# A change to a kernel

A Trainium2 kernel in raw Bass. Each change is traced through the code before it is run; then its result is given, and at the end why.

## The inputs

From the reference program:

~~~python
D_MODEL = 1024
BATCH = 1
SEQ = 2048
DEPTH = 2
CHUNK = 64
D_MIX = D_MODEL
N_GROUPS = 4
GROUP_W = D_MIX // N_GROUPS
HEAD_DIM = 64
N_HEADS_G = GROUP_W // HEAD_DIM
FOX_BLOCK = 128
SWA_WINDOW = 128
SWA_CHUNKS = SWA_WINDOW // CHUNK
SWA_KV_HEADS = 2
KV_W = SWA_KV_HEADS * HEAD_DIM
RWKV_LORA = 64
RWKV_PRE = 3 * GROUP_W + 2 * RWKV_LORA
CONV_WIDTH = 3
ROPE_THETA = 10000.0
EPS = 1e-6
RWKV_LN_EPS = 64e-5
IN_COLS = (GROUP_W, GROUP_W, GROUP_W, N_HEADS_G, GROUP_W,
           RWKV_PRE, GROUP_W,
           GROUP_W, KV_W, KV_W, GROUP_W,
           GROUP_W, GROUP_W, GROUP_W, GROUP_W)
D_IN = 3 * GROUP_W + N_HEADS_G + GROUP_W + RWKV_PRE + GROUP_W + GROUP_W + 2 * KV_W + GROUP_W + 4 * GROUP_W
kernel_name = "hybrid_fox_rwkv7_swa_shortconv_trunk"
_drawn_inputs = setup_inputs
def setup_inputs(seed: int = 0) -> dict:
    key = jax.random.key(seed)
    ks = jax.random.split(key, 24)
    f32 = jnp.float32
    L = DEPTH
    def nrm(k, shape, scale):
        return jax.random.normal(k, shape, f32) * scale
    return {
        "x": nrm(ks[0], (BATCH, SEQ, D_MODEL), 1.0),
        "norm_g": 1.0 + nrm(ks[1], (L, D_MODEL), 0.02),
        "w_in": nrm(ks[2], (L, D_MODEL, D_IN), D_MODEL ** -0.5),
        "fox_b_f": 2.0 + nrm(ks[3], (L, N_HEADS_G), 0.5),
        "fox_q_norm": 1.0 + nrm(ks[4], (L, HEAD_DIM), 0.02),
        "fox_k_norm": 1.0 + nrm(ks[5], (L, HEAD_DIM), 0.02),
        "rwkv_mu": jax.random.uniform(ks[6], (L, RWKV_PRE), f32),
        "rwkv_w0": -3.0 + nrm(ks[7], (L, GROUP_W), 0.5),
        "rwkv_w_up": nrm(ks[8], (L, RWKV_LORA, GROUP_W), 0.1 * RWKV_LORA ** -0.5),
        "rwkv_a0": nrm(ks[9], (L, GROUP_W), 0.1),
        "rwkv_a_up": nrm(ks[10], (L, RWKV_LORA, GROUP_W), 0.5 * RWKV_LORA ** -0.5),
        "rwkv_k_k": 0.85 + nrm(ks[11], (L, GROUP_W), 0.05),
        "rwkv_k_a": 1.0 + nrm(ks[12], (L, GROUP_W), 0.05),
        "rwkv_r_k": nrm(ks[13], (L, N_HEADS_G, HEAD_DIM), 0.1),
        "rwkv_ln_g": 1.0 + nrm(ks[14], (L, GROUP_W), 0.02),
        "rwkv_ln_b": nrm(ks[15], (L, GROUP_W), 0.02),
        "swa_sinks": nrm(ks[16], (L, N_HEADS_G), 0.5),
        "swa_q_norm": 1.0 + nrm(ks[17], (L, HEAD_DIM), 0.02),
        "swa_k_norm": 1.0 + nrm(ks[18], (L, HEAD_DIM), 0.02),
        "conv_w": nrm(ks[19], (L, CONV_WIDTH, GROUP_W), CONV_WIDTH ** -0.5),
        "w_out": nrm(ks[20], (L, D_MIX, D_MODEL), D_MIX ** -0.5),
    }
def setup_inputs(seed=0):
    import zlib
    import numpy as np
    out = dict(_drawn_inputs(seed))
    spreads = {}
    factors = {'fox_q_norm': 8.0,
     'fox_k_norm': 8.0,
     'rwkv_w_up': 8.0,
     'rwkv_a0': 3.029,
     'rwkv_k_k': 4.39,
     'rwkv_ln_g': 7.222,
     'rwkv_ln_b': 6.724,
     'swa_sinks': 8.0,
     'swa_q_norm': 8.0,
     'swa_k_norm': 8.0}
    for name, (base, spread) in spreads.items():
        noise = np.random.default_rng([zlib.crc32(name.encode()), seed]).standard_normal(out[name].shape)
        drawn = base * np.exp(spread * noise) if base else spread * noise
        out[name] = __import__('jax').numpy.asarray(drawn.astype(out[name].dtype))
    for name, factor in factors.items():
        out[name] = (out[name] * factor).astype(out[name].dtype)
    return out
~~~

## The kernel

This version passes the check below. Parts that the changes do not touch are left out, as marked.

~~~python
import concourse.bass as bass
from concourse import mybir
from contextlib import ExitStack
import numpy as np
F32 = mybir.dt.float32
F32R = mybir.dt.float32r
BF16 = mybir.dt.bfloat16
ALU = mybir.AluOpType
ACT = mybir.ActivationFunctionType
AX = mybir.AxisListType
L, T, DM = 2, 2048, 1024
GW, HD, NH = 256, 64, 4
DIN = 3972
KC = DM // 128
TB = 512
# ... lines 16 to 18 left out
CH = 64
# ... lines 20 to 23 left out
C_GN, C_CW, C_SINK, C_BF, NPAR = 29, 36, 42, 46, 47
# ... lines 25 to 29 left out
class Phase:
# ... lines 31 to 37 left out
    def sb(self, n, shape, dt=F32):
        return self.ctx.enter_context(self.nc.sbuf_tensor(f"{self.name}_{n}", shape, dt))
    def ps(self, n, shape, dt=F32):
        return self.ctx.enter_context(self.nc.psum_tensor(f"{self.name}_{n}", shape, dt))
    def sem(self, n):
        self.sems.append(self.nc.alloc_semaphore(f"{self.name}_{n}"))
# ... lines 44 to 47 left out
class Projector:
# ... lines 49 to 68 left out
    def act_split(self, act, q, m=128):
# ... lines 70 to 73 left out
        self.nc.scalar.activation(self.w_hi[q][:, :, 0:m], self.raw[:, :, 0:m], ACT.Copy).then_inc(self.whi_rdy, 1)
# ... lines 75 to 79 left out
    def pe_tile(self, pe, q, m=128, par=None, frees=0):
        M = self.nc.tensor.matmul
# ... lines 82 to 107 left out
    def sp_store(self, sp, r, b, m=128, par=None):
# ... lines 109 to 112 left out
def phase_project(nc, l, x, w_in, par, consts, projT, h_hi, h_lo):
    with ExitStack() as ctx:
        P = Phase(nc, ctx, f"pj{l}")
        two = range(2)
        pars, ident = P.sb("pars", [128, NPAR]), P.sb("ident", [128, 128])
        NX, NG, BT = 4, 3, TB // 128
# ... lines 119 to 125 left out
        names = ("c_in", "c_rdy", "z_st", "r_rdy", "x_rdy", "pt_rdy", "hg_rdy", "hi_rdy", "lo_rdy")
# ... lines 127 to 139 left out
        def _(sp):
# ... lines 141 to 145 left out
            sp.dma_start(ident[:], consts[:, 0:128]).then_inc(s["c_in"], 16)
# ... lines 147 to 169 left out
        def _(act):
            A = nc.scalar.activation
# ... lines 172 to 176 left out
            for t in range(NT + 2):
                if t < NT:
                    act.wait_ge(x_in[t % NX], 16 * (t // NX + 1))
                    A(sq[:], xb[t % NX][:], ACT.Square, accum_out=ms[:, t:t + 1])
                    act.drain()
                    A(rst[:, t:t + 1], ms[:, t:t + 1], ACT.Ln, bias=eps[:], scale=1.0 / DM)
                    act.drain()
                    A(rst[:, t:t + 1], rst[:, t:t + 1], ACT.Exp, scale=-0.5).then_inc(s["r_rdy"], 1)
                if t > 1:
                    act.wait_ge(s["hg_rdy"], t - 1)
                    A(h_hi[:, :, (t - 2) * 128:(t - 1) * 128], hg[(t - 2) % NG][:], ACT.Copy).then_inc(s["hi_rdy"], 1)
# ... lines 188 to 212 left out
        def _(pe):
            pe.wait_ge(s["c_in"], 32)
            def turn(t):
                pe.wait_ge(s["x_rdy"], t + 1)
                if t > 1:
                    pe.wait_ge(s["hg_rdy"], t - 1)
                for k in range(KC):
                    ins = nc.tensor.transpose(pt[t % 2][:, k, :], xb[t % NX][:, k * 128:(k + 1) * 128], ident[:])
# ... lines 221 to 238 left out
        def _(v):
# ... lines 240 to 245 left out
            for t in range(NT + 3):
                if t < NT:
                    v.wait_ge(s["r_rdy"], t + 1)
                    V.tensor_scalar(xb[t % NX][:], xb[t % NX][:], rst[:, t:t + 1], None, ALU.mult).then_inc(s["x_rdy"], 1)
# ... lines 250 to 265 left out
assert sum(n for _, n in PREP_FILL) == sum(n for _, n in SCAN_FILL) == 3 * KC * NB
def units_done(plan, stage):
    unit, before = 3 * KC, 0
# ... lines 269 to 272 left out
def phase_rwkv_prep(nc, l, projT, par, lora, consts, rw, pend, w_in, h_hi, h_lo):
    with ExitStack() as ctx:
        P = Phase(nc, ctx, f"rp{l}")
        two = range(2)
# ... lines 277 to 402 left out
        def _(act):
            A = nc.scalar.activation
            C = nc.scalar.copy
# ... lines 406 to 409 left out
            def body(i, q, row, follows):
# ... lines 411 to 414 left out
                A(th, xs[0:64, 6, :], ACT.Tanh).then_inc(s["th_rdy"], 1)
# ... lines 416 to 418 left out
                for p in two:
                    A(lw[:, p, :], pw[:, p, :], ACT.Tanh, bias=half[:, C_W0 + p:C_W0 + p + 1], scale=0.5)
                for p in two:
                    ins = A(ta2[:, p, :], pa[:, p, :], ACT.Tanh, bias=half[:, C_A0 + p:C_A0 + p + 1], scale=0.5)
# ... lines 423 to 426 left out
                A(pi[:], cum[:], ACT.Exp, scale=-1.0)
                A(pq[:], cmp_[:], ACT.Exp)
                A(pp[:], cum[:], ACT.Exp).then_inc(s["exp_rdy"], 1)
                act.wait_ge(s["mx_rdy"], 1)
                act.sem_inc(s["mx_rdy"], -1)
                A(nrm, nrm, ACT.Ln)
                act.drain()
                A(nrm, nrm, ACT.Exp, scale=-0.5).then_inc(s["nrm_rdy"], 1)
# ... lines 435 to 446 left out
        def _(pe):
            M = nc.tensor.matmul
# ... lines 449 to 476 left out
def phase_rwkv_scan(nc, l, rw, pend, consts, masks, mixT, w_in, projT, h_hi, h_lo):
    with ExitStack() as ctx:
        P = Phase(nc, ctx, f"rs{l}")
        two = range(2)
        half = [slice(0, 64), slice(64, 128)]
        ident = P.sb("ident", [128, 128])
# ... lines 483 to 515 left out
        def _(sp):
            sp.dma_start(ident[:], consts[:, 0:128]).then_inc(s["c_in"], 16)
# ... lines 518 to 548 left out
        def _(pe):
            pe.wait_ge(s["c_in"], 112)
            pe.wait_ge(s["i_ok"], 1)
            M, Tr = nc.tensor.matmul, nc.tensor.transpose
# ... lines 553 to 563 left out
            def body(t, row, e):
# ... lines 565 to 573 left out
                for j in range(4):
                    for p in two:
                        ins = Tr(bk[:, 3 + j // 2, (2 * (j % 2) + p) * 128:(2 * (j % 2) + p + 1) * 128], nat[e][:, j, p, :], ident[:])
# ... lines 577 to 616 left out
                for c, rdy, done, f in ((0, "s2_d", "s_m", "c0"), (1, "s_d", "s2_m", "c1")):
# ... lines 618 to 627 left out
                    ins.then_inc(s[done], 1)
                    fill(f)
                take(pe, s["yn_d"])
                for p in two:
                    ins = Tr(bk[:, 3, p * 128:(p + 1) * 128], yq[:, 2 * p:2 * p + 2, :], ident[:])
# ... lines 633 to 636 left out
        def _(v):
# ... lines 638 to 647 left out
            def body(t, row, e):
# ... lines 649 to 687 left out
                V.tensor_reduce(ym[:, :, 0], yt[:], AX.X, ALU.add)
                v.drain()
                V.scalar_tensor_tensor(yc[:], ym[:].to_broadcast([128, NH, 64]), -1.0 / HD, yt[:], ALU.mult, ALU.add)
# ... lines 691 to 693 left out
                V.tensor_reduce(yv[:, :, 0], yq[:], AX.X, ALU.add)
                v.drain()
                V.tensor_scalar(yv[:], yv[:], 1.0 / HD, LN_EPS, ALU.mult, ALU.add)
# ... lines 697 to 702 left out
        def _(act):
# ... lines 704 to 707 left out
            C, A = nc.scalar.copy, nc.scalar.activation
# ... lines 709 to 712 left out
            def body(t, nxt, e):
# ... lines 714 to 753 left out
                A(yv[:], yv[:], ACT.Ln)
                act.drain()
                A(yv[:], yv[:], ACT.Exp, scale=-0.5)
# ... lines 757 to 767 left out
def phase_head_norm(nc, l, projT, par, consts, rope, fa):
    with ExitStack() as ctx:
        P = Phase(nc, ctx, f"hn{l}")
        tiles = [(r * 128, False) for r in range(4)] + [(R_SQ + r * 128, True) for r in range(3)]
        NX, NR = len(tiles), 2 * len(tiles)
# ... lines 773 to 775 left out
        gather, spread = P.sb("gather", [128, NX, NR]), P.sb("spread", [NR, NX, 128])
# ... lines 777 to 780 left out
        rs, sw = P.sb("rs", [NR, T]), P.sb("sw", [128, T])
# ... lines 782 to 789 left out
        def _(sp):
# ... lines 791 to 793 left out
            sp.dma_start(spread[:], consts[0:NR, C_SPREAD:NCONST].rearrange("p (j c) -> p j c", j=NX)).then_inc(s["c_in"], 16)
# ... lines 795 to 808 left out
        def _(act):
            A = nc.scalar.activation
            for j in range(NX):
# ... lines 812 to 815 left out
                A(sq[j % 2][:], x[j][:], ACT.Square).then_inc(sq_rdy[j % 2], 1)
                if j == 1:
                    act.wait_ge(s["z_rdy"], 1)
                    act.sem_inc(s["z_rdy"], -1)
                    A(g[:], g[:], ACT.Exp, scale=-1.0)
                    act.drain()
                    A(g[:], g[:], ACT.Ln, bias=1.0).then_inc(s["e_rdy"], 1)
            act.wait_ge(s["cum_rdy"], 1)
            act.sem_inc(s["cum_rdy"], -1)
            A(F4[:, 0, :].bitcast(F32R), g[:], ACT.Copy, scale=-1.0).then_inc(s["fhi_rdy"], 1)
            act.wait_ge(s["v_rdy"], 1)
            act.sem_inc(s["v_rdy"], -1)
            A(rs[:], rs[:], ACT.Ln)
            act.drain()
            A(rs[:], rs[:], ACT.Exp, scale=-0.5).then_inc(s["r_rdy"], 1)
        @block.tensor
        def _(pe):
            M = nc.tensor.matmul
            for q in range(2):
                pe.sem_inc(sq_free[q], 1)
            pe.wait_ge(s["c_in"], 64)
            for j in range(NX):
                pe.wait_ge(sq_rdy[j % 2], 1)
                pe.sem_inc(sq_rdy[j % 2], -1)
                for c in range(0, T, TB):
                    ins = M(bk[0][0:NR, c:c + TB], gather[:, j, :], sq[j % 2][:, c:c + TB], start=(j == 0), stop=(j == NX - 1))
                ins.then_inc(sq_free[j % 2], 1)
            pe.drain().then_inc(s["ss_rdy"], 1)
            pe.wait_ge(s["r_rdy"], 1)
            pe.sem_inc(s["r_rdy"], -1)
            for n, (j, turn) in enumerate(steps):
                pe.wait_ge(s["bk_free"], 1)
                pe.sem_inc(s["bk_free"], -1)
                for c in range(0, T, TB):
                    if turn:
                        ins = M(bk[n % 2][:, c:c + TB], perm[:], x[j][:, c:c + TB], start=True, stop=True)
                    else:
                        ins = M(bk[n % 2][:, c:c + TB], spread[:, j, :], rs[:, c:c + TB], start=True, stop=True)
                ins.then_inc(s["bk_rdy"], 1)
        @block.vector
        def _(v):
            V = nc.vector
            v.wait_ge(s["f_in"], 16)
            v.sem_inc(s["f_in"], -16)
            v.wait_ge(s["c_in"], 64)
            V.tensor_scalar(f[:], f[:], pars[0:4, C_BF:C_BF + 1], None, ALU.add)
            v.drain()
            V.scalar_tensor_tensor(g[:], f[:], -1.0, f[:], ALU.mult, ALU.max).then_inc(s["z_rdy"], 1)
            V.tensor_copy(gsc[:], pars[:, C_GN:C_GN + 7])
            v.drain()
            for c in (0, 4):
                V.tensor_scalar(gsc[:, c:c + 2], gsc[:, c:c + 2], HD ** -0.5, None, ALU.mult)
            V.memset(one[:], 1.0)
            V.memset(F4[:, 2:4, :], 1.0)
            v.wait_ge(s["e_rdy"], 1)
            v.sem_inc(s["e_rdy"], -1)
            V.scalar_tensor_tensor(f[:], f[:], 0.0, g[:], ALU.min, ALU.subtract)
            v.drain()
            V.tensor_tensor_scan(g[:], one[:], f[:], 0.0, ALU.mult, ALU.add).then_inc(s["cum_rdy"], 1)
            v.wait_ge(s["fhi_rdy"], 1)
            v.sem_inc(s["fhi_rdy"], -1)
            V.scalar_tensor_tensor(F4[:, 1, :], g[:], -1.0, F4[:, 0, :], ALU.mult, ALU.subtract).then_inc(s["F_rdy"], 1)
            v.wait_ge(s["ss_rdy"], 1)
            v.sem_inc(s["ss_rdy"], -1)
            V.tensor_scalar(rs[:], bk[0][0:NR, :], 1.0 / HD, EPS, ALU.mult, ALU.add).then_inc(s["v_rdy"], 1)
            v.drain().then_inc(s["bk_free"], 2)
            for n, (j, turn) in enumerate(steps):
                v.wait_ge(s["bk_rdy"], 1)
                v.sem_inc(s["bk_rdy"], -1)
                if turn:
                    if j == 4:
                        v.wait_ge(s["rope_in"], 16)
                        v.sem_inc(s["rope_in"], -16)
                    v.drain()
                    V.tensor_tensor(sw[:], bk[n % 2][:], cs[:, 1, :], ALU.mult).then_inc(s["bk_free"], 1)
                    V.tensor_tensor(x[j][:], x[j][:], cs[:, 0, :], ALU.mult)
                    v.drain()
                    V.tensor_tensor(x[j][:], x[j][:], sw[:], ALU.add).then_inc(s["o_rdy"], 1)
                else:
                    V.scalar_tensor_tensor(x[j][:], x[j][:], gsc[:, j:j + 1], bk[n % 2][:], ALU.mult, ALU.mult).then_inc(s["bk_free"], 1)
                    if not tiles[j][1]:
                        v.drain().then_inc(s["o_rdy"], 1)
def phase_fox(nc, l, projT, fa, consts, mixT):
    with ExitStack() as ctx:
        P = Phase(nc, ctx, f"fx{l}")
        two = range(2)
        NQ, QT = T // TB, TB // 128
        NR = 2 * NQ
        KX = HD + 3
        ident, cm = P.sb("ident", [128, 128]), P.sb("cm", [128, 128])
        identb, cmb = P.sb("identb", [128, 128], BF16), P.sb("cmb", [128, 128], BF16)
        ones = P.sb("ones", [128, HD])
        rq, rk = ([P.sb(f"{n}{h}", [HD, 2, TB]) for h in two] for n in ("rq", "rk"))
        rv = P.sb("rv", [128, 2, TB])
# ... lines 910 to 920 stand in the diff
        ST = [P.ps(f"ST{h}", [128, TB]) for h in two]
        O, LT = P.ps("O", [128, TB]), P.ps("LT", [128, TB])
        names = ("c_in", "c_rdy", "a_split", "d_split", "p_split", "s_rdy", "m_rdy", "x_rdy",
                 "lt_rdy", "lt_free", "l_rdy", "v_rdy", "t_rdy", "p_rdy", "pv_done", "add_d", "add_p", "rl_rdy", "o_free", "rl_free", "yo_rdy")
        s = {n: P.sem(n) for n in names}
        raw_in, v_in, yo_st = ([P.sem(f"{n}{b}") for b in two] for n in ("raw_in", "v_in", "yo_st"))
        block = ctx.enter_context(nc.Block())
        stat = [[(t, c) for t in range(QT * Q, QT * Q + QT) for c in range(Q + 1)] for Q in range(NQ)]
        keys = [QT * Q + QT for Q in range(NQ)]
# ... lines 930 to 959 stand in the diff
            R, j = tiles[n]
            return R % NQ > 0 and j % 2 == 1
        adds_p = [sum(by_pool(i) for i in range(n + 1)) for n in range(len(tiles))]
        adds_d = [n + 1 - adds_p[n] for n in range(len(tiles))]
        @block.sync
        def _(sp):
            sp.dma_start(ident[:], consts[:, 0:128]).then_inc(s["c_in"], 16)
            sp.dma_start(cm[:], consts[:, 1024:1152]).then_inc(s["c_in"], 16)
            def store(R):
                p, Q = R // NQ, R % NQ
                sp.wait_ge(s["yo_rdy"], R + 1)
                sp.dma_start(mixT[2 * p * HD:2 * p * HD + 128, Q * TB:(Q + 1) * TB], yo[:, R % 2]).then_inc(yo_st[R % 2], 16)
            for R in range(NR):
                p, b = R // NQ, R % NQ
                cols, tok = slice(b * TB, (b + 1) * TB), slice(PAD + b * TB, PAD + (b + 1) * TB)
                if R > 1:
                    sp.wait_ge(s["a_split"], R - 1)
                    sp.wait_ge(s["d_split"], R - 1)
                    sp.wait_ge(s["p_split"], R - 1)
                for h in two:
                    r = (2 * p + h) * HD
                    sp.dma_start(rq[h][:, R % 2], projT[R_FQ + r:R_FQ + r + HD, tok]).then_inc(raw_in[R % 2], 16)
# ... lines 982 to 988 stand in the diff
            for R in range(NR - 4, NR):
                store(R)
            for q in two:
                sp.wait_ge(yo_st[q], 16 * NQ)
        @block.gpsimd
        def _(pool):
            G = nc.gpsimd
            G.memset(ones[:], 1.0)
            G.memset(LS[:], 1.0)
            pool.drain()
            for p in two:
                for h in two:
                    G.tensor_copy(Q2[p][h][HD:KX, :], LS[HD:KX, 0, 0:1].to_broadcast([KX - HD, T]))
            pool.drain().then_inc(s["c_rdy"], 1)
            nt = 0
            for k, R, x in order:
                p, Q = R // NQ, R % NQ
                if k == "r":
                    pool.wait_ge(raw_in[R % 2], 96 * (R // 2 + 1))
                    pool.drain()
                    for h in two:
                        ins = G.tensor_copy(Q1[p][h][HD:128, Q * TB:(Q + 1) * TB], rq[h][:, R % 2])
                    ins.then_inc(s["p_split"], 1)
                if k == "m":
                    if by_pool(nt):
                        lo = max(0, x - QT * Q) * 128
                        pool.wait_ge(s["p_rdy"], 2 * (nt + 1))
# ... lines 1016 to 1022 stand in the diff
                    nt += 1
        @block.tensor
        def _(pe):
            M, Tr = nc.tensor.matmul, nc.tensor.transpose
            pe.wait_ge(s["c_in"], 32)
            pe.wait_ge(s["c_rdy"], 2)
            ns = nt = 0
            late = None
            def values(R, j, i):
                p, Q = R // NQ, R % NQ
                lo = max(0, j - QT * Q) * 128
                pe.wait_ge(s["p_rdy"], 2 * (i + 1))
                if j == 0 and R > 0:
                    pe.wait_ge(s["o_free"], R)
                for h in two:
                    ins = M(O[64 * h:64 * h + 64, lo:TB], vs[p][:, j, 64 * h:64 * h + 64], prob[i % NP][:, h, lo:TB], start=(j == 0), stop=(j == keys[Q] - 1))
                ins.then_inc(s["pv_done"], 1)
            for k, R, x in order:
# ... lines 1041 to 1048 stand in the diff
                if k == "s":
                    t, c = stat[Q][x]
                    w = width(t, c)
                    if x == 0:
                        pe.wait_ge(s["a_split"], R + 1)
                        pe.wait_ge(raw_in[R % 2], 96 * (R // 2 + 1))
                    if ns > 1:
                        pe.wait_ge(s["m_rdy"], ns - 1)
                    for h in two:
                        ins = M(SS[ns % 2][:, h, 0:w], Q2[p][h][0:HD + 2, t * 128:(t + 1) * 128], K2[p][h][0:HD + 2, c * TB:c * TB + w], start=True, stop=(c < Q))
                        if c == Q:
                            ins = M(SS[ns % 2][:, h, w - 128:w], identb[:], cmb[:], start=False, stop=True)
                    ins.then_inc(s["s_rdy"], 1)
# ... lines 1062 to 1072 stand in the diff
                    if x == 0:
                        pe.wait_ge(s["d_split"], R + 1)
                        pe.wait_ge(s["p_split"], R + 1)
                        pe.wait_ge(s["l_rdy"], R + 1)
                        pe.wait_ge(s["v_rdy"], R + 1)
                    for h in two:
                        if nt > 0:
                            pe.wait_ge(s["p_rdy"], 2 * nt - 1 + h)
                        o, a, b = ST[h][:, lo:TB], slice(x * 128, (x + 1) * 128), slice(Q * TB + lo, (Q + 1) * TB)
                        M(o, K1[p][h][:, a], Q1[p][h][:, b], start=True, stop=False)
                        ins = M(o, K2[p][h][:, a], Q2[p][h][:, b], start=False, stop=not diag)
                        if diag:
                            ins = M(ST[h][:, lo:lo + 128], cmb[:], identb[:], start=False, stop=True)
                        ins.then_inc(s["t_rdy"], 1)
                    if late is not None:
                        values(*late)
                    late = (R, x, nt)
                    nt += 1
                if k == "o" and R == NR - 1:
                    values(*late)
                if k == "u":
                    n = last[R] - 1
# ... lines 1095 to 1101 stand in the diff
                        for h in two:
                            ins = M(LT[64 * h:64 * h + 64, :], ones[:], sump[R % 2][:, h, :], start=False, stop=True)
                    ins.then_inc(s["lt_rdy"], 1)
        @block.vector
        def _(v):
            V = nc.vector
            v.wait_ge(s["c_in"], 32)
            V.tensor_copy(identb[:], ident[:])
            V.tensor_copy(cmb[:], cm[:])
            v.drain().then_inc(s["c_rdy"], 1)
            ns = nt = 0
            late = None
            def add(R, j, i):
                if by_pool(i):
                    return
                Q = R % NQ
                lo = max(0, j - QT * Q) * 128
# ... lines 1119 to 1125 stand in the diff
                    V.tensor_tensor(sumd[R % 2][:, :, lo:TB], sumd[R % 2][:, :, lo:TB], prob[i % NP][:, :, lo:TB], ALU.add).then_inc(s["add_d"], 1)
            for k, R, x in order:
                p, Q = R // NQ, R % NQ
                if k == "r":
                    c = slice(Q * TB, (Q + 1) * TB)
                    v.wait_ge(s["a_split"], R + 1)
                    for h in two:
                        V.tensor_tensor(Q1[p][h][0:HD, c], rq[h][:, R % 2], Q2[p][h][0:HD, c].bitcast(F32), ALU.subtract)
# ... lines 1134 to 1140 stand in the diff
                    t, c = stat[Q][x]
                    v.wait_ge(s["s_rdy"], ns + 1)
                    V.tensor_reduce(nm[p][:, :, t, c:c + 1], SS[ns % 2][:, :, 0:width(t, c)], AX.X, ALU.max, negate=True).then_inc(s["m_rdy"], 1)
# ... lines 1144 to 1152 stand in the diff
                    late = (R, x, nt)
                    nt += 1
# ... lines 1155 to 1167 stand in the diff
        def _(act):
            A = nc.scalar.activation
            nc.scalar.preload_act_table_set("natural_log_exp_and_others")
# ... lines 1171 to 1177 stand in the diff
                act.drain()
                A(rl[:], rl[:], ACT.Exp, scale=-1.0).then_inc(s["rl_rdy"], 1)
            for k, R, x in order:
                p, Q = R // NQ, R % NQ
                c = slice(Q * TB, (Q + 1) * TB)
                if k == "r":
                    act.wait_ge(raw_in[R % 2], 96 * (R // 2 + 1))
                    if R == 0:
                        act.wait_ge(s["c_rdy"], 2)
                    for h in two:
                        A(Q2[p][h][0:HD, c], rq[h][:, R % 2], ACT.Copy)
                        A(K2[p][h][0:HD, c], rk[h][:, R % 2], ACT.Copy)
                    for h in two:
# ... lines 1191 to 1200 stand in the diff
                        act.wait_ge(s["pv_done"], nt - NP + 1)
                        act.wait_ge(s["add_d"], adds_d[nt - NP])
                        if adds_p[nt - NP]:
                            act.wait_ge(s["add_p"], adds_p[nt - NP])
                    for h in two:
                        act.wait_ge(s["t_rdy"], 2 * nt + 1 + h)
                        A(prob[nt % NP][:, h, lo:TB], ST[h][:, lo:TB], ACT.Exp).then_inc(s["p_rdy"], 1)
                    nt += 1
                if k == "u":
                    inverse(R)
def phase_swa_out(nc, l, projT, rw, par, consts, mixT, w_out, source, target):
    with ExitStack() as ctx:
        P = Phase(nc, ctx, f"so{l}")
        two = range(2)
        half = [slice(0, 64), slice(64, 128)]
        GC = 4
        B = GC * CH
        N = T // B
        KO = (0, 1, 2, 3, 6, 7, 4, 5)
        PAIRS = KO[0::2]
        wo_hi, wo_lo = P.sb("wo_hi", [128, KC, DM], F32R), P.sb("wo_lo", [128, KC, DM], F32R)
        raw = [P.sb(f"raw{e}", [128, DM]) for e in two]
        ident, pars = P.sb("ident", [128, 128]), P.sb("pars", [128, NPAR])
        identb, none = P.sb("identb", [128, 128], BF16), P.sb("none", [128, CH], BF16)
        sink = P.sb("sink", [128, 2, 1])
        q = [P.sb(f"q{e}", [128, 2, B]) for e in two]
        k, v = ([P.sb(f"{n}{e}", [128, PAD + B]) for e in two] for n in ("k", "v"))
        va, pt = P.sb("va", [128, GC, 128]), P.sb("pt", [128, 2, GC, 128])
        pr = [P.sb(f"pr{e}", [128, 2, GC, 128]) for e in two]
        mx, es, ls = ([P.sb(f"{n}{e}", [128, 2, GC]) for e in two] for n in ("mx", "es", "ls"))
        y, g = ([P.sb(f"{n}{e}", [128, KC, B]) for e in two] for n in ("y", "g"))
        cv = [P.sb(f"cv{e}", [128, 3, 2, B + 2]) for e in two]
        bv = [P.sb(f"bv{e}", [128, 2, B]) for e in two]
        th = P.sb("th", [128, KC, B])
        m_hi, m_lo = ([P.sb(f"{n}{e}", [128, KC, B], F32R) for e in two] for n in ("m_hi", "m_lo"))
        NS = 4
        stage = [P.sb(f"stage{d}", [128, TB]) for d in range(NS)]
        S, PT = P.ps("S", [128, 2, GC, 128]), P.ps("PT", [128, 2, GC, 128])
        O, VT = P.ps("O", [128, GC, 2, CH]), P.ps("VT", [128, GC, 128])
        acc = [P.ps(f"acc{e}", [128, TB]) for e in two]
        names = ("c_in", "c_rdy", "s_rdy", "s_free", "x_rdy", "e_rdy", "l_rdy", "p_rdy", "t_rdy", "t_ev", "v_tr", "v_ev", "o_rdy", "o_ev",
                 "th_rdy", "g_rdy", "bv_rdy", "mix_rdy", "hi_rdy", "lo_rdy", "whi_rdy", "wlo_d", "wlo_p", "acc_rdy", "acc_free", "out_rdy")
        s = {n: P.sem(n) for n in names}
        a_in, g_in, y_in, cv_in, raw_in = ([P.sem(f"{n}{e}") for e in two] for n in ("a_in", "g_in", "y_in", "cv_in", "raw_in"))
        x_in, x_st = ([P.sem(f"{n}{d}") for d in range(NS)] for n in ("x_in", "x_st"))
        block = ctx.enter_context(nc.Block())
        periods = range(-1, N)
        def by_pool(i):
            return i % 2 == 1
        @block.sync
        def _(sp):
            def load_attention(n):
                e = n % 2
                if n > 1:
                    sp.wait_ge(s["s_rdy"], n - 1)
                    sp.wait_ge(s["v_tr"], n - 1)
                sp.dma_start(k[e][:], projT[R_SK:R_SK + 128, n * B:n * B + PAD + B]).then_inc(a_in[e], 16)
                for h in two:
                    sp.dma_start(q[e][half[h]], projT[R_SQ + 128 * h:R_SQ + 128 * h + 128, PAD + n * B:PAD + (n + 1) * B].rearrange("(q c) t -> c q t", c=64)).then_inc(a_in[e], 16)
                sp.dma_start(v[e][:], projT[R_SV:R_SV + 128, n * B:n * B + PAD + B]).then_inc(a_in[e], 16)
            def load_rest(n):
                e, tok = n % 2, slice(n * B, (n + 1) * B)
                if n > 1:
                    sp.wait_ge(s["lo_rdy"], 4 * (n - 1))
                for i, r in enumerate((R_CB, R_CC, R_CX)):
                    sp.dma_start(cv[e][:, i], projT[r:r + GW, n * B + PAD - 2:(n + 1) * B + PAD].rearrange("(k p) t -> p k t", p=128)).then_inc(cv_in[e], 16)
                for i, r in ((0, R_FG), (2, R_RG), (6, R_CG)):
                    sp.dma_start(g[e][:, i:i + 2, :], projT[r:r + GW, PAD + n * B:PAD + (n + 1) * B].rearrange("(k p) t -> p k t", p=128)).then_inc(g_in[e], 16)
                for h in two:
                    sp.dma_start(g[e][half[h], 4:6, :], projT[R_SG + 128 * h:R_SG + 128 * h + 128, PAD + n * B:PAD + (n + 1) * B].rearrange("(q c) t -> c q t", c=64)).then_inc(g_in[e], 16)
                sp.dma_start(y[e][:, 0:4, :], mixT[0:512, tok].rearrange("(k p) t -> p k t", p=128)).then_inc(y_in[e], 16)
                sp.dma_start(bv[e][:], rw[5 * GW:6 * GW, tok].rearrange("(k p) t -> p k t", p=128)).then_inc(y_in[e], 16)
            def part(x, n, d):
                return x[n * B + d // 2 * 128:n * B + (d // 2 + 1) * 128, d % 2 * TB:(d % 2 + 1) * TB]
            def load_x(n, d):
                if n > 0:
                    sp.wait_ge(x_st[d], 16 * n)
                sp.dma_start(stage[d][:], part(source, n, d)).then_inc(x_in[d], 16)
            def store(n, d):
                sp.wait_ge(s["out_rdy"], NS * n + d + 1)
                sp.dma_start(part(target, n, d), stage[d][:]).then_inc(x_st[d], 16)
            sp.dma_start(ident[:], consts[:, 0:128]).then_inc(s["c_in"], 16)
# ... lines 1283 to 1305 left out
        def _(act):
            A, C = nc.scalar.activation, nc.scalar.copy
# ... lines 1308 to 1320 left out
            def split(i):
                got[i % 2] += 32 if KO[i] in (4, 5) else 16
                act.wait_ge(raw_in[i % 2], got[i % 2])
                A(wo_hi[:, KO[i], :], raw[i % 2][:], ACT.Copy).then_inc(s["whi_rdy"], 1)
            def exps(n):
                e = n % 2
                act.wait_ge(s["x_rdy"], n + 1)
                A(pr[e][:], pr[e][:], ACT.Exp)
                A(es[e][:], es[e][:], ACT.Exp)
                act.drain().then_inc(s["e_rdy"], 1)
            def rounded(n, i):
# ... lines 1332 to 1335 left out
                A(m_hi[n % 2][:, c:c + 2, :], y[n % 2][:, c:c + 2, :], ACT.Copy).then_inc(s["hi_rdy"], 1)
# ... lines 1337 to 1340 left out
            for n in periods:
                m = n + 1
                if m < N:
# ... lines 1344 to 1347 left out
                    A(th[:], g[e][:], ACT.Tanh, scale=0.5).then_inc(s["th_rdy"], 1)
                    act.wait_ge(y_in[e], 32 * (m // 2 + 1))
                    for p in two:
                        ins = A(bv[e][:, p, :], bv[e][:, p, :], ACT.Identity, bias=pars[:, C_LB + p:C_LB + p + 1])
# ... lines 1352 to 1369 left out
                    C(y[e][:, 4:6, :].rearrange("p q (n t) -> p n q t", t=CH), O[:]).then_inc(s["o_ev"], 1)
# ... lines 1371 to 1409 left out
        def _(pe):
            M, Tr = nc.tensor.matmul, nc.tensor.transpose
# ... lines 1412 to 1427 left out
            def turns(n):
# ... lines 1429 to 1431 left out
                for i in range(GC):
                    for h in two:
                        ins = Tr(PT[:, h, i, :], pr[n % 2][:, h, i, :], ident[:])
# ... lines 1435 to 1437 left out
                for i in range(GC):
                    ins = Tr(VT[:, i, :], v[n % 2][:, i * CH:i * CH + 128], ident[:])
                ins.then_inc(s["v_tr"], 1)
            def values(n):
# ... lines 1442 to 1445 left out
                for i in range(GC):
                    for h in two:
                        ins = M(O[half[h], i], va[:, i, half[h]], pt[:, h, i, :], start=True, stop=True)
# ... lines 1449 to 1465 left out
            for n in periods:
                if n >= 0:
                    product(n, 0)
                if n + 1 < N:
                    turns(n + 1)
# ... lines 1471 to 1481 left out
        def _(ve):
            V = nc.vector
            ve.wait_ge(s["c_in"], 32)
            V.tensor_copy(identb[:], ident[:])
# ... lines 1486 to 1490 left out
            def maxima(n):
                e = n % 2
                ve.wait_ge(s["s_rdy"], n + 1)
                V.tensor_reduce(mx[e][:], S[:], AX.X, ALU.max)
# ... lines 1495 to 1501 left out
                ve.drain().then_inc(s["x_rdy"], 1)
            def sums(n):
# ... lines 1504 to 1507 left out
                V.tensor_reduce(ls[e][:], pr[e][:], AX.X, ALU.add)
# ... lines 1509 to 1582 left out
def hybrid_trunk(nc, x, w_in, w_out, par, lora, consts, masks, rope, out, layers=L, debug=None):
    def dram(n, shape):
        return nc.dram_tensor(n, shape, F32, kind="ExternalOutput" if debug else "Internal").ap()
# ... lines 1586 to 1597 left out
def constants():
# ... lines 1599 to 1614 left out
    turned = lambda a, b: np.concatenate([np.concatenate([a, b], 1), np.concatenate([b, a], 1)], 0)
    m = [twice(low & same_(16), low & same_(32) & ~same_(16), low & ~same_(32)), turned(up & same_(16), upi), turned(up, upi), twice(np.eye(64))]
# ... lines 1617 to 1621 left out
    half = HD // 2
# ... lines 1623 to 1640 left out
def kernel(**inputs):
# ... lines 1642 to 1651 left out
    args = [nc.dram_tensor(n, v.shape, F32, kind="ExternalInput").ap() for n, v in feeds.items()]
    args.append(nc.dram_tensor("out", (T, DM), F32, kind="ExternalOutput").ap())
# ... lines 1654 to 1656 left out
~~~

## The check

Each version is built for the chip and then run in the instruction-level simulator with its race detector on. The run must end, and the outputs must be finite and agree with the reference within bounds. A version can fail by a data race, a semaphore race, a deadlock, NaN or inf, wrong values, a read of memory that it has not written, or a refusal by the build. The simulator fills memory that was never written with NaN and refuses most reads of bytes that still belong to an earlier tile.

## Change 1, to the kernel above

~~~diff
--- before.py
+++ after.py
@@ -910,11 +910,11 @@
         Q1, K1 = ([[P.sb(f"{n}{p}{h}", [128, T], F32R) for h in two] for p in two] for n in ("qa", "ka"))
         Q2, K2 = ([[P.sb(f"{n}{p}{h}", [KX, T], F32R) for h in two] for p in two] for n in ("qb", "kb"))
         vs = [P.sb(f"vs{p}", [128, NT, 128]) for p in two]
-        NP = 3
+        NP = 4
         prob = [P.sb(f"prob{q}", [128, 2, TB]) for q in range(NP)]
         sumd, sump = ([P.sb(f"{n}{e}", [128, 2, TB]) for e in two] for n in ("sumd", "sump"))
         nm = [P.sb(f"nm{p}", [128, 2, NT, NQ]) for p in two]
-        LS = P.sb("LS", [128, 2 * QT, KX])
+        LS = P.sb("LS", [128, QT, KX])
         rl = P.sb("rl", [128, TB])
         yo = P.sb("yo", [128, 2, TB])
         SS = [P.ps(f"SS{q}", [128, 2, TB]) for q in two]
@@ -930,30 +930,43 @@
         def width(t, c):
             return min(TB, (t + 1) * 128 - c * TB)
         def plan():
-            order = [("r", 0, 0), ("v", 0, 0)] + [("s", 0, n) for n in range(len(stat[0]))] + [("x", 0, 0), ("r", 1, 0), ("l", 0, 0)]
+            beside = []
             for R in range(NR):
-                beside = []
-                if R + 1 < NR:
-                    beside = [("v", R + 1, 0)] + [("s", R + 1, n) for n in range(len(stat[(R + 1) % NQ]))] + [("x", R + 1, 0)]
-                n = keys[R % NQ]
-                for j in range(n):
+                beside += [("r", R, 0), ("v", R, 0)] + [("s", R, n) for n in range(len(stat[R % NQ]))] + [("x", R, 0)]
+            turns, order, done, ns, nm = [], [], 0, 0, 0
+            total = sum(len(stat[R % NQ]) for R in range(NR))
+            def ahead(goal):
+                nonlocal done, ns
+                while done < len(beside) and (ns < goal or beside[done][0] == "x"):
+                    order.append(beside[done])
+                    ns += beside[done][0] == "s"
+                    if beside[done][0] == "x":
+                        turns.append((nm + 1, ("l", beside[done][1], 0)))
+                    done += 1
+            def turned(now):
+                while turns and turns[0][0] <= now:
+                    order.append(turns.pop(0)[1])
+            ahead(len(stat[0]))
+            turned(1)
+            ahead(len(stat[0]) + 2)
+            for R in range(NR):
+                for j in range(keys[R % NQ]):
+                    turned(nm)
                     order.append(("m", R, j))
-                    if R > 0 and j == 1:
+                    nm += 1
+                    if R > 0 and j == 0:
                         order.append(("o", R - 1, 0))
-                    if R > 0 and j == 3:
+                    if R > 0 and j == 2:
                         order.append(("u", R - 1, 0))
-                    if j == 1 and R + 2 < NR:
-                        order.append(("r", R + 2, 0))
-                    if j < n - 2:
-                        order.extend(beside[len(beside) * j // (n - 2):len(beside) * (j + 1) // (n - 2)])
-                    if j == n - 2 and R + 1 < NR:
-                        order.append(("l", R + 1, 0))
+                    if j < keys[R % NQ] - 1:
+                        lead = min(nm, 24) * 3 // 2 + max(0, nm - 24) * 19 // 20
+                        ahead(min(total, len(stat[0]) + 2 + lead))
             return order + [("o", NR - 1, 0), ("u", NR - 1, 0)]
         order = plan()
         lt_n = {}
         for k, R, x in order:
-            for h in (two if k == "l" else (0,) if k in "vu" else ()):
-                lt_n[k, R, h] = len(lt_n) + 1
+            if k in "lvu":
+                lt_n[k, R] = len(lt_n) + 1
         tiles = [(R, j) for R in range(NR) for j in range(keys[R % NQ])]
         last = [sum(keys[r % NQ] for r in range(R + 1)) for R in range(NR)]
         def by_pool(n):
@@ -982,7 +995,7 @@
                     sp.dma_start(rk[h][:, R % 2], projT[R_FK + r:R_FK + r + HD, tok]).then_inc(raw_in[R % 2], 16)
                     sp.dma_start(K2[p][h][HD:KX, cols].bitcast(F32), fa[4 * (2 * p + h):4 * (2 * p + h) + 3, cols]).then_inc(raw_in[R % 2], 16)
                 if R > 1:
-                    sp.wait_ge(s["lt_rdy"], lt_n["v", R - 2, 0])
+                    sp.wait_ge(s["lt_rdy"], lt_n["v", R - 2])
                 sp.dma_start(rv[:, R % 2], projT[R_FV + 2 * p * HD:R_FV + 2 * p * HD + 128, tok]).then_inc(v_in[R % 2], 16)
                 if R > 3:
                     store(R - 4)
@@ -1016,7 +1029,7 @@
                         pool.drain()
                         if x == 1:
                             if R > 2:
-                                pool.wait_ge(s["lt_rdy"], lt_n["u", R - 2, 0])
+                                pool.wait_ge(s["lt_rdy"], lt_n["u", R - 2])
                             G.tensor_copy(sump[R % 2][:], prob[nt % NP][:]).then_inc(s["add_p"], 1)
                         else:
                             G.tensor_tensor(sump[R % 2][:, :, lo:TB], sump[R % 2][:, :, lo:TB], prob[nt % NP][:, :, lo:TB], ALU.add).then_inc(s["add_p"], 1)
@@ -1041,8 +1054,8 @@
                 p, Q = R // NQ, R % NQ
                 if k == "v":
                     pe.wait_ge(v_in[R % 2], 16 * (R // 2 + 1))
-                    if lt_n[k, R, 0] > 1:
-                        pe.wait_ge(s["lt_free"], lt_n[k, R, 0] - 1)
+                    if lt_n[k, R] > 1:
+                        pe.wait_ge(s["lt_free"], lt_n[k, R] - 1)
                     for j in range(QT):
                         ins = Tr(LT[:, j * 128:(j + 1) * 128], rv[:, R % 2, j * 128:(j + 1) * 128], ident[:])
                     ins.then_inc(s["lt_rdy"], 1)
@@ -1062,11 +1075,10 @@
                     ns += 1
                 if k == "l":
                     pe.wait_ge(s["x_rdy"], R + 1)
-                    for h in two:
-                        pe.wait_ge(s["lt_free"], lt_n[k, R, h] - 1)
-                        for j in range(QT):
-                            ins = Tr(LT[0:KX, j * 128:(j + 1) * 128], LS[:, QT * h + j, :], ident[:])
-                        ins.then_inc(s["lt_rdy"], 1)
+                    pe.wait_ge(s["lt_free"], lt_n[k, R] - 1)
+                    for j in range(QT):
+                        ins = Tr(LT[0:KX, j * 128:(j + 1) * 128], LS[:, j, :], ident[:])
+                    ins.then_inc(s["lt_rdy"], 1)
                 if k == "m":
                     lo = max(0, x - QT * Q) * 128
                     diag = x >= QT * Q
@@ -1095,7 +1107,7 @@
                     pe.wait_ge(s["add_d"], adds_d[n])
                     if Q > 0:
                         pe.wait_ge(s["add_p"], adds_p[n])
-                    pe.wait_ge(s["lt_free"], lt_n[k, R, 0] - 1)
+                    pe.wait_ge(s["lt_free"], lt_n[k, R] - 1)
                     for h in two:
                         ins = M(LT[64 * h:64 * h + 64, :], ones[:], sumd[R % 2][:, h, :], start=True, stop=(Q == 0))
                     if Q > 0:
@@ -1119,7 +1131,7 @@
                 v.wait_ge(s["p_rdy"], 2 * (i + 1))
                 if j == 0:
                     if R > 1:
-                        v.wait_ge(s["lt_rdy"], lt_n["u", R - 2, 0])
+                        v.wait_ge(s["lt_rdy"], lt_n["u", R - 2])
                     V.tensor_copy(sumd[R % 2][:], prob[i % NP][:]).then_inc(s["add_d"], 1)
                 else:
                     v.drain()
@@ -1134,7 +1146,7 @@
                         ins = V.tensor_tensor(K1[p][h][HD:128, c], rk[h][:, R % 2], K2[p][h][0:HD, c].bitcast(F32), ALU.subtract)
                     ins.then_inc(s["d_split"], 1)
                 if k == "v":
-                    v.wait_ge(s["lt_rdy"], lt_n[k, R, 0])
+                    v.wait_ge(s["lt_rdy"], lt_n[k, R])
                     V.tensor_copy(vs[p][:, QT * Q:QT * Q + QT, :], LT[:].rearrange("p (j c) -> p j c", j=QT)).then_inc(s["lt_free"], 1)
                     v.drain().then_inc(s["v_rdy"], 1)
                 if k == "s":
@@ -1144,9 +1156,12 @@
                     ns += 1
                 if k == "x":
                     if R > 0:
-                        v.wait_ge(s["lt_rdy"], lt_n["l", R - 1, 1])
+                        v.wait_ge(s["lt_rdy"], lt_n["l", R - 1])
                     v.drain()
-                    V.tensor_reduce(LS[:, :, HD + 2:KX].rearrange("p (h t) o -> p h (t o)", h=2), nm[p][:, :, QT * Q:QT * Q + QT, 0:Q + 1], AX.X, ALU.min).then_inc(s["x_rdy"], 1)
+                    for h in two:
+                        a = (HD + 2, HD // 2 + 2)[h]
+                        ins = V.tensor_reduce(LS[:, :, a:a + 1].rearrange("p t o -> p (t o)"), nm[p][:, h, QT * Q:QT * Q + QT, 0:Q + 1], AX.X, ALU.min)
+                    ins.then_inc(s["x_rdy"], 1)
                 if k == "m":
                     if late is not None:
                         add(*late)
@@ -1155,13 +1170,9 @@
                 if k == "o":
                     if R == NR - 1:
                         add(*late)
-                    v.wait_ge(s["pv_done"], last[R])
-                    if R > 1:
-                        v.wait_ge(yo_st[R % 2], 16 * (R // 2))
-                    V.tensor_copy(yo[:, R % 2], O[:]).then_inc(s["o_free"], 1)
                 if k == "u":
                     v.wait_ge(s["rl_rdy"], R + 1)
-                    v.drain()
+                    v.wait_ge(s["o_free"], R + 1)
                     V.tensor_tensor(yo[:, R % 2], yo[:, R % 2], rl[:], ALU.mult).then_inc(s["rl_free"], 1)
                     v.drain().then_inc(s["yo_rdy"], 1)
         @block.scalar
@@ -1171,7 +1182,7 @@
             nt = 0
             late = None
             def inverse(R):
-                act.wait_ge(s["lt_rdy"], lt_n["u", R, 0])
+                act.wait_ge(s["lt_rdy"], lt_n["u", R])
                 if R > 0:
                     act.wait_ge(s["rl_free"], R)
                 A(rl[:], LT[:], ACT.Ln).then_inc(s["lt_free"], 1)
@@ -1191,10 +1202,17 @@
                         A(K1[p][h][0:HD, c], rk[h][:, R % 2], ACT.Copy)
                     act.drain().then_inc(s["a_split"], 1)
                 if k == "l":
+                    act.wait_ge(s["lt_rdy"], lt_n[k, R])
                     for h in two:
-                        act.wait_ge(s["lt_rdy"], lt_n[k, R, h])
-                        A(Q2[p][h][HD:KX, c], LT[HD:KX, :], ACT.Copy).then_inc(s["lt_free"], 1)
+                        a = (HD, HD // 2)[h]
+                        ins = A(Q2[p][h][HD:KX, c], LT[a:a + 3, :], ACT.Copy)
+                    ins.then_inc(s["lt_free"], 1)
                     act.drain().then_inc(s["l_rdy"], 1)
+                if k == "o":
+                    act.wait_ge(s["pv_done"], last[R])
+                    if R > 1:
+                        act.wait_ge(yo_st[R % 2], 16 * (R // 2))
+                    A(yo[:, R % 2], O[:], ACT.Copy).then_inc(s["o_free"], 1)
                 if k == "m":
                     lo = max(0, x - QT * Q) * 128
                     if nt >= NP:
~~~

### Trace

1. The diff, hunk by hunk.
 - `NP` 3 to 4: `prob` gets a fourth slot of [128, 2, 512] fp32. `LS` goes from [128, 8, 67] to [128, 4, 67].
 - `plan()` is rewritten: `beside` becomes one stream over all rounds, with `ahead`, `turned` and `turns`. `lt_n` is keyed by (k, R), one LT use per "l".
 - SP, Pool, PE, Vector and ACT: the `lt_n` keys lose their third index.
 - PE "l": one set of four transposes into LT and one `lt_rdy` increment.
 - Vector "x": two `tensor_reduce` into LS columns 66 and 34, with `x_rdy` on the second.
 - Vector "o": the copy of O is removed. Vector "u": a wait on `o_free` replaces a drain.
 - ACT "l": one wait and two copies from LT rows 64:67 and 32:35, with one `lt_free`. ACT "o": copies O to `yo` and increments `o_free`.

2. Space, in bytes per partition of the fox phase.
 - ident and cm 1024, identb and cmb 512, ones 256: 1792.
 - rq and rk 16384, rv 4096: running 22272.
 - Q1, K1, Q2, K2: 16 tensors of 8192 = 131072, running 153344.
 - vs 16384, running 169728. prob 4 x 4096, running 186112. sumd and sump 16384, running 202496.
 - nm 2 x 512 = 1024, LS 4 x 67 x 4 = 1072, rl 2048, yo 4096: total 210736.
 - The Trainium skill's SBUF page leaves about 208 KiB after the descriptor scratch. The total is about 2,100 below that. PSUM is unchanged: SS 4 banks, ST 2, O 1, LT 1. The printed allocations fit.

3. Does head 1's row come out right with the folded LS? `G.memset(LS[:], 1.0)` fills all 67 columns. "x" writes column 66 for h=0 and `HD // 2 + 2` = 34 for h=1. After the transpose, LT rows 64, 65, 66 hold 1, 1, negated max of head 0, and rows 32, 33, 34 hold 1, 1, negated max of head 1. `A(Q2[p][h][HD:KX, c], LT[a:a+3, :], ACT.Copy)` puts both at Q2 rows 64:67. Starts 32 and 64 are quadrant starts and ScalarE may read PSUM. The output [128, 4] matches the input [128, 4, Q+1] reduced over its last axis. The values are right.

4. LT counters for the first uses: v0 = 1, l0 = 2, v1 = 3. PE "l" 0 waits `lt_free` >= 1, which Vector's copy of LT gives. PE "v" 1 waits `lt_free` >= 2, which ACT's second copy gives; the first copy precedes it in ACT's FIFO. The closure holds for these uses.

5. Now the plan by hand. QT = 4 and NQ = 4, so the lengths of `stat[Q]` are 4, 8, 12, 16 and `keys` = 4, 8, 12, 16; `total` = 80. `beside` begins r0, v0, four s0, x0, r1, v1, eight s1, x1.
 - `ahead(4)`: r0, v0, s0 x 4, ns = 4. The loop continues for the "x": x0 is appended, and turns = [(1, l0)]. Next is r1 with ns = 4, so it stops.
 - `turned(1)`: l0.
 - `ahead(6)`: r1, v1, s1.0, s1.1, ns = 6.
 The condition for round 1 is that all eight s1, x1 and l1 stand before m(1,0). That means ns = 12.

6. Round 0, trip by trip, with goal = 6 + lead.
 - j=0: m(0,0), nm = 1, lead = 1*3//2 = 1, goal 7, ns = 7.
 - j=1: m(0,1), nm = 2, lead = 3, goal 9, ns = 9.
 - j=2: m(0,2), nm = 3, lead = 9//2 = 4, goal 10, ns = 10.
 - j=3: m(0,3), nm = 4. `if j < keys[R % NQ] - 1` is 3 < 3, false, so `ahead` is not called.
 Round 0 ends with ns = 10. s1.6, s1.7 and x1 are still in `beside`, and `turns` is empty.

7. Can anything put them in before m(1,0)? At R=1, j=0 the first act is `turned(nm)` = `turned(4)` with `turns` empty. Then `order.append(("m", 1, 0))` runs. Only afterwards comes `ahead` with nm = 5, lead 7, goal 13: it appends s1.6, s1.7, x1 with turn (nm + 1 = 6, l1), then r2, v2 and one s2. So l1 lands before m(1,2), as `turned(6)` first holds when nm = 6. The order is m(1,0), ..., x1, ..., m(1,1), ..., l1, m(1,2).

8. What does m(1,0) need? PE at x == 0: `pe.wait_ge(s["l_rdy"], R + 1)`, that is `l_rdy` >= 2. The only increment is ACT's `act.drain().then_inc(s["l_rdy"], 1)` in its "l" branch, once per round; l0 has given 1. ACT's l1 first waits `lt_rdy` >= lt_n["l", 1], which PE's l1 transposes raise. PE's l1 comes after m(1,0) in PE's own stream. PE is stopped at the wait, so those transposes are never issued.

9. Could ACT go past it? ACT follows the same `order`. At m(1,0) it has nt = 4 and waits `t_rdy` >= 2*4+1 = 9, but PE has issued only eight `t_rdy` increments in round 0. ACT stops too, before its l1. Vector stops no later than the `s_rdy` wait for s1.6, which PE has not issued. No engine can raise `l_rdy` to 2, so the cycle is closed on every schedule.

10. Does a later round behave otherwise? Round 2 needs ns = 24. The last `ahead` in round 1 is at nm = 11: lead = 33//2 = 16, goal 22, again two short. Round 3 needs 40: nm = 23 gives lead 34, goal 40, x3 is appended with turn 24, and `turned(24)` emits l3 before m(3,0). So rounds 1 and 2 fail and round 3 would be in order.

11. Anything met before the stall? In round 0 the prob slots 0..3 are each used once. PE's "s" trips reuse SS after `m_rdy` >= ns - 1. x0 writes LS after `s_rdy`, which PE raises only after `c_rdy` 2, behind Pool's memset and drain. No "o" or "u" is reached: o0 comes after m(1,0). The moved O copy, with ACT waiting on `pv_done` and `yo_st` and Vector's "u" waiting on `o_free`, is never run.

12. Ranking. The certain fault is the plan: PE waits at m(1,0) for `l_rdy` >= 2 while the l1 transposes that feed it stand later in its own queue. Space, operands and the early LT counts close with the printed figures, and no race is found in the prefix. The forecast is a deadlock in the first fox phase, at the start of round 1.

Verdict before the run: it deadlocks (chance of passing: 3 in 100).

### Result

The version deadlocked.

~~~text
DeadlockException: Deadlock detected!
simulate(): machine quiescent with 16 timeline(s) still parked — deadlock:
  core 0 I-12491: parked on SemWait { wait: SyncWait { sync_type: semaphore, id: 102, ant_name: Some("fx0_a_split"), wait_mode: sem_ge_imm, wait_value: Some(3), wait_reg: None }, receive_overhead_ns: 0 }
  core 0 I-12574: parked on SemWait { wait: SyncWait { sync_type: semaphore, id: 113, ant_name: Some("fx0_p_rdy"), wait_mode: sem_ge_imm, wait_value: Some(12), wait_reg: None }, receive_overhead_ns: 8 }
  core 0 I-12819: parked on SemWait { wait: SyncWait { sync_type: semaphore, id: 110, ant_name: Some("fx0_l_rdy"), wait_mode: sem_ge_imm, wait_value: Some(2), wait_reg: None }, receive_overhead_ns: 12 }
  core 0 I-14050: parked on SemWait { wait: SyncWait { sync_type: semaphore, id: 105, ant_name: Some("fx0_s_rdy"), wait_mode: sem_ge_imm, wait_value: Some(11), wait_reg: None }, receive_overhead_ns: 7 }
  core 0 I-14459: parked on SemWait { wait: SyncWait { sync_type: semaphore, id: 112, ant_name: Some("fx0_t_rdy"), wait_mode: sem_ge_imm, wait_value: Some(9), wait_reg: None }, receive_overhead_ns: 8 }
[cut]
~~~

## Trying a fix

Steps 6 to 9 found it: `fx0_l_rdy` 2 is PE at m(1,0), `fx0_t_rdy` 9 ACT, `fx0_s_rdy` 11 Vector at s1.6. Round 2 ends at 22 of 24; round 7 repeats it, 79 of 80 at nm = 63. The last `ahead` of each round must reach the next `x`.

~~~diff
--- before.py
+++ after.py
@@ -961,5 +961,6 @@
                     if j < keys[R % NQ] - 1:
                         lead = min(nm, 24) * 3 // 2 + max(0, nm - 24) * 19 // 20
-                        ahead(min(total, len(stat[0]) + 2 + lead))
+                        need = sum(len(stat[r % NQ]) for r in range(min(R + 2, NR))) if j == keys[R % NQ] - 2 else 0
+                        ahead(max(need, min(total, len(stat[0]) + 2 + lead)))
             return order + [("o", NR - 1, 0), ("u", NR - 1, 0)]
         order = plan()
~~~

The goals at nm = 3, 11 and 63 become 12, 24 and 80, so x1, x2 and x7 are appended there. Their turns fall due at 4, 12 and 64, before m(1,0), m(2,0) and m(7,0). Each l still precedes the next x, and LT numbers follow the order. No space is added. The remaining risk is a race in the moved O copy or in the folded LS, which the deadlock hid; their printed waits close. Chance of passing: 88 in 100.

The patched version passed the check.

The pass confirms that the three raised goals end the deadlock, and it showed no race in the moved O copy or the folded `LS`; the patched version was not run on a chip. The cause's "Round 2 ends at 22 of 24" is wrong: round 1 ends at 22, and round 2 needs 24. The patch cures the fault. It makes the pacing less even at the three raised trips: for example, three "s" steps at nm = 3 instead of one.

## Why change 1 failed

The deciding rule comes from the code: an engine cannot pass its own wait, and here only instructions behind that wait, in the same stream, lead to the increment. The earlier plan was protected by its slices of `beside`, which ended before trip n - 2, and by `if j == n - 2 and R + 1 < NR`, which then emitted the next round's "l". A chip would hang too (not run).

The trace in hindsight. The forecast was right, by the real cause. Steps 6 to 9 decided it, and they hold.

Step 10 stops at round 3. Continued, it meets one more short round: the last `ahead` of round 6 has nm = 63 and goal 6 + 36 + 37 = 79 of 80, so round 7 would stall as well (not run with that round alone left short).

The message confirms step 9's stops for ACT and Vector. The patched version keeps `NP = 4`, the folded `LS` and the moved O copy, so its pass bears out steps 2 and 3 in the simulator, and it ran the O copy that step 11 found unreached. Step 2 took `NT` = 16 from a line left out.

To carry over. When a fixed schedule shared by several in-order engines is replaced by a pacing formula, compute at each round boundary whether every producer step that the round's first tile waits for has already been emitted, including the trips that a guard skips.
